# Two transformer layers with three attention kinds and a product-key expert layer

A Trainium2 kernel in raw Bass, and a series of changes to it. Each change is traced through the code, then its result is given.

Each of the `L = 2` layers normalises and modulates the residual `xT`, projects it, runs three kinds of attention, adds the output projection, and then runs an expert layer in a hidden pass and an output pass. The sync engine streams weight blocks through a ring of `RING = 4` slots; the scalar and vector engines scale and split each block except the `mod` ones into two fp16 halves, and the tensor engine multiplies them into the PSUM pairs `pair[0]` to `pair[3]`. The hidden pass borrows `xT` as four staging slots for rows going to `hdram`, while `xdram` holds the residual. The output pass brings hidden rows and gates back group by group into `hid` and `gate`. Counting semaphores alone order the engines and DMAs, for example `inputs_in`, `split_done`, `used`, `gelu_done`, `hid_out` and `olow_done`.

## The inputs

The reference program's inputs, by name, type and shape:

~~~text
x_prompt: float32 [1, 128, 1024]
x_sample: float32 [1, 512, 1024]
cache_a_k: float32 [1, 2, 128, 6, 64]
cache_a_v: float32 [1, 2, 128, 6, 64]
cache_b_k: float32 [1, 2, 128, 4, 2, 32]
cache_b_v: float32 [1, 2, 128, 4, 64]
cache_c_k: float32 [1, 2, 128, 2, 64]
cache_c_v: float32 [1, 2, 128, 2, 64]
c: float32 [1, 1024]
c_ctx: float32 [1024]
w_mod: float32 [2, 1024, 6144]
b_mod: float32 [2, 6144]
norm_g: float32 [2, 2, 1024]
w_in: float32 [2, 1024, 2560]
w_out: float32 [2, 1024, 1024]
na_rpb: float32 [2, 6, 15, 31]
diff_lambda: float32 [2, 4, 32]
diff_subln: float32 [2, 64]
gqa_qk_norm: float32 [2, 2, 64]
peer_wq: float32 [2, 1024, 2048]
peer_keys: float32 [2, 8, 2, 128, 128]
peer_u: float32 [2, 16384, 1024]
peer_v: float32 [2, 16384, 1024]
final_g: float32 [1024]
~~~

## The kernel

This version passes the check below. Parts that the changes do not touch are left out, as marked.

~~~python
import math
from contextlib import ExitStack
import numpy as np
import concourse.bass as bass
from concourse import mybir
F32 = mybir.dt.float32
U32 = mybir.dt.uint32
F16 = mybir.dt.float16
ALU = mybir.AluOpType
ACT = mybir.ActivationFunctionType
AX_X = mybir.AxisListType.X
P = 128
D = 1024
KC = D // P
L = 2
NLAT, NCTX = 512, 128
TOK = NLAT + NCTX
TT = TOK // P
GRID_W, ROWS = 64, NLAT // 64
EPS = 1e-6
NEG = -1.0e30
LOWEST = -3.0e38
CQ, CK, BQ, BK, AQ, AK = 0, 3, 4, 6, 8, 11
NQK = 14
VW = 768
NV = VW // P
NWIN = NQK + NV
B_SCALE = 32.0 ** -0.5
BROWS = 14
HEADS, TOPK, NK = 8, 16, 128
HC = 2 * HEADS
NGROUP, GJ = 16, 8
NU = NGROUP * GJ
UA = 16
EXP_AFTER = 11
NMOD = 48
RING = 4
HSLOT = 4
EXPONENT = 0x7F800000
TOP = 14
TINY = 2.0 ** -100
POSTS = 12
GTOK, GB = 16, 4
GTURNS = P // GTOK
OCHUNKS = (0, 1, 2, 5, 6, 7, 3, 4)
NDESC = NWIN + HC + NU
NRES = KC + NGROUP * KC
OPAIR = (2, 1)
NPROB = 6
LAG_T, LAG_V = 3, 4
GLINKS = 7
CONSTS = [("ident", 128), ("ones", 128), ("pairsum", 128), ("rotB", 128), ("rotC", 128),
          ("iota", 128), ("iota16", 16), ("mask", 64)]
TABLES = [("cosC", 512), ("sinC", 512), ("cosB", 512), ("sinB", 512)]
COLS = [("bmod", L * NMOD), ("gain", L * 2 * KC), ("fgain", KC), ("qkgain", L * 2), ("subln", L)]
def offsets(parts):
    out, at = {}, 0
    for name, n in parts:
        out[name] = at
        at += n
    return out, at
CO, NCONST = offsets(CONSTS)
TO, NTABLE = offsets(TABLES)
FO, NCOLS = offsets(COLS)
def attention_plan():
    maps, items, units = [], [], []
    for kind, chunks in (("A", 3), ("B", 2), ("C", 3)):
        for ch in range(chunks):
            for t in range(TT):
                for hh in range(2):
                    per = 2 if kind == "B" else 1
                    for c in range(per):
                        if kind == "A":
                            q, k, kp, kn, cc = AQ + ch, AK + ch, 64 * hh, 64, 3 + ch
                        elif kind == "B":
                            m = 2 * (2 * ch + hh) + c
                            q, k, kp, kn, cc = BQ + m // 4, BK + m // 4, 32 * (m % 4), 32, 1 + m // 4
# ... lines 78 to 86 left out
MAPS, ITEMS, UNITS = attention_plan()
NMAP, NITEM, NUNIT = len(MAPS), len(ITEMS), len(UNITS)
BY_LAST = {it["last"]: i for i, it in enumerate(ITEMS)}
UNIT_BY_LAST = {ITEMS[u["last"]]["last"]: i for i, u in enumerate(UNITS)}
SCALED = {m: i for i, m in enumerate([m for m, x in enumerate(MAPS) if x["kind"] != "B" or x["c"] == 1])}
MIXED = {i: n for n, i in enumerate([i for i, x in enumerate(ITEMS) if x["kind"] == "B"])}
NSCALED, NMIXED = len(SCALED), len(MIXED)
FIRST_MOD = 16
MOD_IN = [[(l, m) for m in range(FIRST_MOD, NMOD)] + [(l + 1, m) for m in range(FIRST_MOD) if l + 1 < L]
# ... lines 96 to 105 left out
BLOCK = block_plan()
ORDER = list(BLOCK)
SPLIT = {key: i for i, key in enumerate(k for k in ORDER if k[0] != "mod")}
MODS = {key: i for i, key in enumerate(k for k in ORDER if k[0] == "mod")}
SEGMENTS = [(SPLIT["win", 0, 0], SPLIT["win", 0, NWIN - 1]), (SPLIT["wout", 0, 0], SPLIT["win", 1, NWIN - 1]),
            (SPLIT["wout", 1, 0], SPLIT["ex", 1, 2 * NU - 1])]
SPLIT_KEYS = list(SPLIT)
def segment(b):
    return next(x for x in SEGMENTS if x[0] <= b <= x[1])
def ahead(k, seg):
    return seg[0] <= k <= seg[1]
def build(nc, a):
    with ExitStack() as ctx:
        def sb(name, shape, dt=F32):
            return ctx.enter_context(nc.sbuf_tensor(name, shape, dt))
        def sem(name):
            return ctx.enter_context(nc.semaphore(name))
# ... lines 123 to 153 left out
        WORK = 32900
# ... lines 155 to 196 left out
        oneh2 = cand.rearrange("p (t i) -> p t i", i=P)
        hid = [at(i * GJ * TOK, GJ, TOK) for i in range(2)]
        gate = [at((2 + i) * GJ * TOK, GJ, TOK) for i in range(2)]
        hidHL = [at((4 + i) * GJ * TOK, GJ * TOK).bitcast(F16).rearrange("p (s j t) -> p s j t", s=2, j=GJ)
                 for i in range(2)]
        psum = ctx.enter_context(nc.psum_tensor("psum", [P, 8, 512], F32))
        pair = [psum[:, 2 * i:2 * i + 2, :].rearrange("p b n -> p (b n)") for i in range(4)]
        modps = psum[:, 7, 0:L * NMOD * 2].rearrange("p (l m s) -> p l m s", l=L, s=2)
        def con(name, p=P):
            return const[0:p, CO[name]:CO[name] + dict(CONSTS)[name]]
        def tab(name):
            return table[:, TO[name]:TO[name] + 512]
        def col(name, i):
            return cols[:, FO[name] + i:FO[name] + i + 1]
        gdram = nc.dram_tensor("gate_matrix", (P, P, TOK), F32, kind="Internal").ap()
        hdram = nc.dram_tensor("hidden", (P, P, TOK), F32, kind="Internal").ap()
        xdram = nc.dram_tensor("residual", (P, KC, TOK), F32, kind="Internal").ap()
        inputs_in = sem("inputs_in")
        residual_in = sem("residual_in")
        landed = [sem(f"landed{i}") for i in range(RING)]
        mod_used = sem("mod_used")
        bmax_done = sem("bmax_done")
        ball_done = sem("ball_done")
        scale_done = sem("scale_done")
        high_done = sem("high_done")
        split_done = sem("split_done")
        used = sem("used")
        descale_done = sem("descale_done")
        xmax_done = sem("xmax_done")
        xall_done = sem("xall_done")
        xhigh_in = sem("xhigh_in")
        xhigh_done = sem("xhigh_done")
        oscale_done = sem("oscale_done")
        ohigh_done = sem("ohigh_done")
        olow_done = sem("olow_done")
        bpow_done = sem("bpow_done")
        gate_set = sem("gate_set")
# ... lines 234 to 275 left out
        bn_fin = sem("bn_fin")
        wout_added = sem("wout_added")
        keys_in = sem("keys_in")
        keyscore = sem("keyscore")
# ... lines 280 to 285 left out
        onehot = sem("onehot")
        g_mm = [sem(f"g_mm{q}") for q in range(GB)]
        g_evac = [sem(f"g_evac{q}") for q in range(GB)]
        g_stored = sem("g_stored")
        hid_out = [sem(f"hid_out{i}") for i in range(HSLOT)]
        x_out = sem("x_out")
        x_in = sem("x_in")
        g_landed = [sem(f"g_landed{i}") for i in range(2)]
        gelu_done = sem("gelu_done")
        hid_ready = sem("hid_ready")
        y_added = sem("y_added")
        y_ready = sem("y_ready")
        y_stored = sem("y_stored")
        PROJ = NWIN + HC
        NORMS = 2 * L + 1
        ROOTS = 2 + 4 + 2
        def roots(l, i):
            return l * ROOTS + i + 1
        N_INPUTS = 4
        block = ctx.enter_context(nc.Block())
        @block.sync
        def _(sp):
            for dst, src in ((cT[:], a["cT"]), (const[:], a["const"]), (cols[:], a["cols"]),
                             (lam[:], a["lam"].partition_broadcast(P))):
                sp.dma_start(dst, src).then_inc(inputs_in, 16)
            def load(key, src):
                n = BLOCK[key]
                if n >= RING:
                    before = ORDER[n - RING]
                    if before[0] == "mod":
                        sp.wait_ge(mod_used, MODS[before] + 1)
                    else:
                        sp.wait_ge(split_done, SPLIT[before] + 1)
                sp.dma_start(ring[:, n % RING], src).then_inc(landed[n % RING], 16)
            def hidden_pass(l):
                n0, b0 = BLOCK["ex", l, 0], SPLIT["ex", l, 0]
                src = a["expert"][l]
                def store(i, k):
                    sp.wait_ge(gelu_done, i * GJ + (NU * l + k + 1))
                    sp.dma_start(hdram[bass.ds(i * GJ + k, 1)].rearrange("o i t -> i (o t)"),
                                 xT[:, k % HSLOT, :]).then_inc(hid_out[k % HSLOT], 16)
                for k in range(GJ):
                    load(("ex", l, k), src[k])
                    if k == 2:
                        sp.wait_ge(hlow_done, KC * (2 * l + 2))
                        sp.dma_start(xdram, xT[:]).then_inc(x_out, 16)
                with sp.Fori(1, NGROUP) as i:
                    for k in range(GJ):
                        n = n0 + k
                        sp.wait_ge(split_done, i * GJ + (b0 + k - RING + 1))
                        sp.dma_start(ring[:, n % RING], src[i * GJ + k]).then_inc(landed[n % RING], 16)
                        store(i - 1, k)
                return store
            def output_pass(l, store):
                n0, b0 = BLOCK["ex", l, NU], SPLIT["ex", l, NU]
                src = a["expert"][l]
                def inputs(g, b, part):
                    if part == 0:
                        for k in range(HSLOT):
                            sp.wait_ge(hid_out[k], g * 32 + 32 * (NGROUP * l + 1))
                    js = slice(GJ // 2 * (part // 2), GJ // 2 * (part // 2 + 1))
                    dst, src_ = (gate[b], gdram) if part % 2 else (hid[b], hdram)
                    sp.dma_start(dst[:, js, :], src_.rearrange("(g j) i t -> g i j t", j=GJ)[g][:, js, :]
                                 ).then_inc(g_landed[b], 16)
                for k in range(RING):
                    load(("ex", l, NU + k), src[NU + k])
                    store(NGROUP - 1, k)
                    if k == 1:
                        sp.wait_ge(g_stored, 16 * TT * (l + 1))
                        for part in range(4):
                            inputs(0, 0, part)
                for part in range(4):
                    inputs(1, 1, part)
                for k in range(RING, GJ):
                    store(NGROUP - 1, k)
                for k in range(HSLOT):
                    sp.wait_ge(hid_out[k], 32 * NGROUP * (l + 1))
                sp.dma_start(xT[:], xdram).then_inc(x_in, 16)
                for k in range(RING, GJ):
                    load(("ex", l, NU + k), src[NU + k])
                def step(g, b):
                    for k in range(GJ):
                        n = n0 + k
                        sp.wait_ge(split_done, g * GJ + (b0 + k - RING + 1))
                        sp.dma_start(ring[:, n % RING], src[NU + g * GJ + k]).then_inc(landed[n % RING], 16)
                        if k == 0:
                            sp.wait_ge(hid_ready, (g - 1) * 2 + (2 * NGROUP * l + 2))
                        if k < 4:
                            inputs(g + 1, 1 - b, k)
                with sp.Fori(0, (NGROUP - 2) // 2) as i:
                    step(i * 2 + 1, 1)
                    step(i * 2 + 2, 0)
                for k in range(GJ):
                    load(("ex", l, NU + (NGROUP - 1) * GJ + k), src[NU + (NGROUP - 1) * GJ + k])
            for m in range(FIRST_MOD):
                load(("mod", 0, m), a["w_mod"][0, m])
            sp.dma_start(xT[:], a["xT"]).then_inc(residual_in, 16)
            for l in range(L):
                for i in range(NWIN):
                    load(("win", l, i), a["w_in"][l, i])
                for b, m in MOD_IN[l]:
                    load(("mod", b, m), a["w_mod"][b, m])
                for i in range(KC):
                    load(("wout", l, i), a["w_out"][l, i])
                for i in range(HC):
                    load(("wq", l, i), a["w_query"][l, i])
                output_pass(l, hidden_pass(l))
            sp.wait_ge(y_ready, 1)
            sp.dma_start(a["out_yT"], hT[:]).then_inc(y_stored, 16)
            sp.wait_ge(y_stored, 16)
            sp.wait_ge(kv_stored, 16 * 4 * L)
        @block.tensor
        def _(pe):
            def take(b):
                pe.wait_ge(split_done, b + 1)
                return split[:, b % RING]
            def wide(out, lhsT_of, rhs_of, ks, width=TOK):
                for lo, hi_ in ((0, 512), (512, width)):
                    if lo >= hi_:
                        continue
                    for k in range(ks):
                        last = pe.matmul(out[:, lo:hi_], lhsT_of(k), rhs_of(k)[:, lo:hi_],
                                         start=(k == 0), stop=(k == ks - 1))
                return last
            PASSES = ((0, 0), (0, 1), (1, 0))
            def wide3(out, w, x, order=range(KC), ready=None, count=0):
                for lo, hi_ in ((0, 512), (512, TOK)):
                    for s, k in enumerate(order):
                        if ready is not None and lo == 0:
                            pe.wait_ge(ready, count + s + 1)
                        for n, (i, j) in enumerate(PASSES):
                            last = pe.matmul(out[:, lo:hi_], w[:, i, k, :], x[:, j, k, lo:hi_],
                                             start=(s == 0 and n == 0), stop=(s == KC - 1 and n == 2))
                return last
            def mod_block(l, m):
                n = BLOCK["mod", l, m]
                pe.wait_ge(landed[n % RING], 16 * (n // RING + 1))
                w = ring[:, n % RING]
                for k in range(KC):
                    last = pe.matmul(modps[:, l, m, :], w[:, k, :], cT[:, k, :], start=(k == 0), stop=(k == KC - 1))
                last.then_inc(mod_used, 1)
            def norm(ni):
                for c in range(KC):
                    pe.wait_ge(sq_ready, KC * ni + c + 1)
                    for lo, hi_ in ((0, 512), (512, TOK)):
                        last = pe.matmul(pair[0][:, lo:hi_], con("ones"), sq[:, c % 2, lo:hi_],
                                         start=(c == 0), stop=(c == KC - 1))
                    last.then_inc(sum_step, 1)
            def post(l, p):
                if POSTS * l + p > 0:
                    pe.wait_ge(post_fin, POSTS * l + p)
                if p < 4:
                    pe.wait_ge(c_sq, 4 * l + p + 1)
                    wide(pair[2], lambda k: con("pairsum"), lambda k: sq[:, p % 2, :], 1).then_inc(post_mm, 1)
                else:
                    ch = p - 4
                    pe.wait_ge(proj_evac, PROJ * l + ch + 1)
                    rot = con("rotC" if ch < BQ else "rotB")
                    pe.matmul(pair[2][:, 0:NLAT], rot, qk[:, ch, 0:NLAT], start=True, stop=True).then_inc(post_mm, 1)
            def project(l):
                for i in range(NWIN):
# ... lines 447 to 462 left out
            def attention(l):
# ... lines 464 to 467 left out
                for n in range(NMAP + LAG_V):
# ... lines 469 to 483 left out
                    if n - LAG_T in BY_LAST:
# ... lines 485 to 490 left out
                        if i > 0:
                            pe.wait_ge(pt_done, NITEM * l + i)
                        src = prob[:, it["first"] % NPROB, :]
                        for b in range(TT if it["t"] < TT - 1 else 1):
                            last = pe.transpose(pair[2][:, b * P:(b + 1) * P], src[:, b * P:(b + 1) * P], con("ident"))
                        last.then_inc(tr_done, 1)
                    if n - LAG_V in BY_LAST:
# ... lines 498 to 501 left out
                            pe.wait_ge(o_evac, NUNIT * l + it["unit"])
                        out = psum[64 * it["hh"]:64 * it["hh"] + 64, 6, 0:P]
                        vs = slice(it["vcol"], it["vcol"] + 64)
                        pt = probT[:, i % 2, :]
                        if it["t"] < TT - 1:
                            for b in range(TT):
                                last = pe.matmul(out, vN[:, b, vs] if b < TT - 1 else vc[:, vs],
                                                 pt[:, b * P:(b + 1) * P], start=(b == 0), stop=(b == TT - 1))
                        else:
                            last = pe.matmul(out, vN[:, TT - 1, vs], pt[:, 0:P], start=True, stop=True)
                        last.then_inc(pv_done, 1)
                for b in range(2):
                    pe.wait_ge(b_sq, 2 * l + b + 1)
                    wide(pair[b], lambda k: con("pairsum"), lambda k: sq[:, b, :], 1).then_inc(bn_mm, 1)
            def out_projection(l):
                for c in range(KC):
                    if c >= 2:
                        pe.wait_ge(wout_added, KC * l + c - 1)
                    wide3(pair[OPAIR[c % 2]], take(SPLIT["wout", l, c]), oHL, OCHUNKS, None if c else olow_done,
                          KC * l).then_inc(used, 1)
            def queries(l):
                for s in range(HC + 1):
                    if s < HC:
                        if s >= 2:
                            pe.wait_ge(proj_evac, PROJ * l + NWIN + s - 1)
                        wide3(pair[s % 2], take(SPLIT["wq", l, s]), hHL, ready=None if s else hlow_done,
                              count=KC * (2 * l + 1)).then_inc(used, 1)
                    if s >= 1:
                        r = s - 1
                        if r == 0:
                            pe.wait_ge(keys_in, 16 * (l + 1))
                        pe.wait_ge(proj_evac, PROJ * l + NWIN + r + 1)
                        if r >= 2:
                            pe.wait_ge(scores_in, HC * l + r - 1)
                        for t in range(TT):
                            last = pe.matmul(pair[2 + r % 2][:, t * P:(t + 1) * P], qTb[:, r % 2, t * P:(t + 1) * P],
                                             keys[:, r, :], start=True, stop=True)
                        last.then_inc(keyscore, 1)
            def hidden_pass(l):
                b0 = SPLIT["ex", l, 0]
                base = NU * l
                def u_block(i, k):
                    pe.wait_ge(split_done, i * RING + (b0 + k + 1))
                    if not isinstance(i, int) or i * RING + k >= 2:
                        pe.wait_ge(gelu_done, i * RING + (base + k - 1))
                    wide3(pair[k % 2], split[:, (b0 + k) % RING], hHL).then_inc(used, 1)
                for t in range(TT):
                    tile = TT * l + t
                    for k in range(UA):
                        u_block(6 * t + k // RING, k % RING)
# ... lines 552 to 574 left out
            def output_pass(l):
                b0 = SPLIT["ex", l, NU]
                base = NGROUP * KC * l
                def v_group(g, b):
                    pe.wait_ge(hid_ready, g * 2 + (2 * NGROUP * l + 2))
                    for c in range(KC):
                        pe.wait_ge(split_done, g * GJ + (b0 + c + 1))
                        if not isinstance(g, int) or g * KC + c >= 2:
                            pe.wait_ge(y_added, g * KC + (base + c - 1))
                        wide3(pair[2 + c % 2], split[:, (b0 + c) % RING], hidHL[b]).then_inc(used, 1)
                for q in range(GB):
                    pe.wait_ge(g_evac[q], GTURNS * TT * (l + 1) + 1)
                v_group(0, 0)
                with pe.Fori(0, (NGROUP - 2) // 2) as i:
# ... lines 589 to 591 left out
            for q in range(GB):
                pe.sem_inc(g_mm[q], 1)
            pe.wait_ge(inputs_in, 16 * N_INPUTS)
            pe.wait_ge(c_ready, 1)
            for m in range(FIRST_MOD):
# ... lines 597 to 608 left out
        def _(act):
            act.wait_ge(inputs_in, 16 * N_INPUTS)
            act.activation(cexp[:], cT[:], ACT.Exp, scale=-1.0).then_inc(silu_exp, 1)
            act.wait_ge(lam_sum, 1)
            act.activation(lsum[:], lsum[:], ACT.Exp).then_inc(lam_exp, 1)
            def high(b):
                act.wait_ge(scale_done, b + 1)
                if b >= RING:
                    act.wait_ge(used, b - RING + 1)
                n = BLOCK[SPLIT_KEYS[b]]
                act.activation(split[:, b % RING, 0], ring[:, n % RING], ACT.Copy,
                               scale=bscale[:, b % RING:b % RING + 1]).then_inc(high_done, 1)
            def high_at(b0, n0, off, k):
                act.wait_ge(scale_done, off + (b0 + k + 1))
                act.wait_ge(used, off + (b0 + k - RING + 1))
                act.activation(split[:, (b0 + k) % RING, 0], ring[:, (n0 + k) % RING], ACT.Copy,
                               scale=bscale[:, (b0 + k) % RING:(b0 + k) % RING + 1]).then_inc(high_done, 1)
            def slot(b):
                if ahead(b + 2, segment(b)):
                    high(b + 2)
            def norm(ni):
                if ni % 2 == 1:
                    act.wait_ge(wout_added, KC * (ni // 2 + 1))
                elif ni == 0:
                    act.wait_ge(residual_in, 16)
                else:
                    act.wait_ge(y_added, NGROUP * KC * (ni // 2))
                for c in range(KC):
                    if c >= 2:
                        act.wait_ge(sum_step, KC * ni + c - 1)
                    act.activation(sq[:, c % 2, :], xT[:, c, :], ACT.Square).then_inc(sq_ready, 1)
                root(*((ni // 2, 0) if ni % 2 == 0 else (ni // 2, 7)))
                if ni < 2 * L:
                    for c in range(KC):
                        act.wait_ge(xhigh_in, KC * ni + c + 1)
                        act.activation(hHL[:, 0, c, :], y32[:, c, :], ACT.Copy).then_inc(xhigh_done, 1)
            def root(l, i):
                act.wait_ge(var_ready, roots(l, i))
                act.activation(var, var, ACT.Sqrt).then_inc(sd_ready, 1)
            def project(l):
                for i in range(NWIN):
                    b = SPLIT["win", l, i]
                    slot(b)
                    act.wait_ge(used, b + 1)
                    act.wait_ge(descale_done, NDESC * l + i + 1)
                    scale = descale[:, b % RING:b % RING + 1]
                    src = pair[i % 2][:, 0:TOK]
                    if i < NQK:
                        act.activation(qk[:, i, :], src, ACT.Copy, scale=scale).then_inc(proj_evac, 1)
                    else:
                        m = i - NQK
                        act.activation(vN[:, :, m * P:(m + 1) * P], src.rearrange("p (t d) -> p t d", t=TT),
                                       ACT.Copy, scale=scale).then_inc(proj_evac, 1)
                    if 3 <= i < 7:
# ... lines 663 to 669 left out
            def attention(l):
                for n in range(NMAP + LAG_V):
# ... lines 672 to 680 left out
                    if n - LAG_T in BY_LAST:
# ... lines 682 to 684 left out
                        if i >= 2:
                            act.wait_ge(pv_done, NITEM * l + i - 1)
                        act.activation(probT[:, i % 2, 0:w], pair[2][:, 0:w], ACT.Copy).then_inc(pt_done, 1)
                    if n - LAG_V in UNIT_BY_LAST:
                        u = UNIT_BY_LAST[n - LAG_V]
# ... lines 690 to 699 left out
                for n, c in enumerate(OCHUNKS):
# ... lines 701 to 703 left out
                    if c in (3, 4):
                        act.wait_ge(bn_fin, 2 * l + c - 2)
                    act.activation(oHL[:, 0, c, :], oT[:, c, :], ACT.Copy, scale=vscale[:]).then_inc(ohigh_done, 1)
            def out_projection(l):
                for c in range(KC):
                    slot(SPLIT["wout", l, c])
            def queries(l):
                act.wait_ge(kv_stored, 16 * 4 * (l + 1))
                for s in range(HC + 1):
                    if s < HC:
                        b = SPLIT["wq", l, s]
                        slot(b)
                        act.wait_ge(used, b + 1)
                        act.wait_ge(descale_done, NDESC * l + NWIN + s + 1)
                        if s >= 2:
                            act.wait_ge(keyscore, HC * l + s - 1)
                        act.activation(qTb[:, s % 2, :], pair[s % 2][:, 0:TOK], ACT.Copy,
                                       scale=descale[:, b % RING:b % RING + 1]).then_inc(proj_evac, 1)
                    if s >= 1:
                        r = s - 1
                        act.wait_ge(keyscore, HC * l + r + 1)
                        act.activation(scores[:, :, r, :],
                                       pair[2 + r % 2][:, 0:TOK].rearrange("p (t d) -> p t d", t=TT),
                                       ACT.Copy).then_inc(scores_in, 1)
            def hidden_pass(l):
                n0, b0 = BLOCK["ex", l, 0], SPLIT["ex", l, 0]
                def gelu(i, k):
                    high_at(b0, n0, i * RING, k + 2)
                    act.wait_ge(used, i * RING + (b0 + k + 1))
                    act.wait_ge(descale_done, i * RING + (NDESC * l + NWIN + HC + k + 1))
                    if not isinstance(i, int) or 2 * NGROUP * l + i > 0:
                        act.wait_ge(hid_out[k], i * 16 + 32 * NGROUP * l)
                    act.activation(xT[:, k, :], pair[k % 2][:, 0:TOK], ACT.Gelu_apprx_tanh,
                                   scale=descale[:, (b0 + k) % RING:(b0 + k) % RING + 1]).then_inc(gelu_done, 1)
                act.wait_ge(x_out, 16 * (l + 1))
                for t in range(TT):
# ... lines 740 to 748 left out
                    if tile > 0:
                        act.wait_ge(g_stored, 16 * tile)
                    with act.Fori(0, 2) as i:
                        for s4 in range(GTURNS // 2):
# ... lines 753 to 759 left out
                    for q in range(GB):
                        act.wait_ge(g_evac[q], GTURNS * (tile + 1) + 1)
                    act.dma_start(gdram.rearrange("j i t -> i j t")[:, :, t * P:(t + 1) * P], gst).then_inc(g_stored, 16)
                for k in range(GJ):
                    gelu((NU - GJ) // RING + k // RING, k % RING)
            def output_pass(l):
                n0, b0 = BLOCK["ex", l, NU], SPLIT["ex", l, NU]
                def hidden_high(g, b, half):
                    if half == 0:
                        act.wait_ge(hscale_done, g + (NGROUP * l + 1))
                    act.activation(hidHL[b][:, 0, 4 * half:4 * half + 4, :], hid[b][:, 4 * half:4 * half + 4, :],
                                   ACT.Copy, scale=hscale[:, b:b + 1]).then_inc(hhigh_done, 1)
                def step(g, b):
                    for c in range(KC):
                        high_at(b0, n0, g * GJ, c + 2)
                        if c in (4, 5):
                            hidden_high(g + 1, 1 - b, c - 4)
# ... lines 777 to 799 left out
        def _(dve):
            links = [0]
            def link(ins):
                links[0] += 1
                ins.then_inc(dve_chain, 1)
                dve.wait_ge(dve_chain, links[0])
            dve.wait_ge(silu_exp, 1)
            link(dve.tensor_scalar(cexp[:], cexp[:], 1.0, None, ALU.add))
            link(dve.reciprocal(cexp[:], cexp[:]))
            dve.tensor_tensor(cT[:], cT[:], cexp[:], ALU.mult).then_inc(c_ready, 1)
            link(dve.tensor_tensor(lprod[:], lam[:, :, 0:4:2, :], lam[:, :, 1:4:2, :], ALU.mult))
            dve.tensor_reduce(lsum[:], lprod[:], AX_X, ALU.add).then_inc(lam_sum, 1)
            dve.wait_ge(lam_exp, 1)
            link(dve.tensor_tensor(nlam[:], lsum[:, :, 1], lsum[:, :, 0], ALU.subtract))
            for l in range(L):
                init = 0.8 - 0.6 * math.exp(-0.3 * l)
                dve.tensor_scalar(nlam[:, l:l + 1], nlam[:, l:l + 1], -init, None, ALU.add).then_inc(lam_ready, 1)
                dve.tensor_scalar(col("qkgain", 2 * l), col("qkgain", 2 * l), 0.125, None, ALU.mult)
                link(dve.tensor_scalar(col("subln", l), col("subln", l), 1.0 - init, None, ALU.mult))
            def power(pow_, scale, src):
                link(dve.tensor_scalar(pow_.bitcast(U32), src.bitcast(U32), EXPONENT, None, ALU.bitwise_and))
                return dve.tensor_scalar(scale.bitcast(U32), pow_.bitcast(U32), -1.0, float((254 + TOP) << 23),
                                         ALU.mult, ALU.add)
            def tick(nb, turns, k, has=lambda j: True):
                off = turns * RING
                def one(j):
                    return slice(j % RING, j % RING + 1)
# ... lines 827 to 847 left out
            def tick_at(b):
                seg = segment(b)
                k = b + 4
                nb = BLOCK[SPLIT_KEYS[min(k, seg[1])]] - min(k, seg[1])
                tick(nb, 0, k, lambda j: ahead(j, seg))
            def prologue(seg):
                nb = BLOCK[SPLIT_KEYS[seg[0]]] - seg[0]
                for k in range(seg[0], seg[0] + 4):
                    tick(nb, 0, k, lambda j: ahead(j, seg))
            def descales(b, const_=1.0):
                dve.tensor_scalar(descale[:, b % RING:b % RING + 1], bpow[:, b % RING:b % RING + 1], xinv[:],
                                  const_ * 2.0 ** -TOP, ALU.mult, ALU.mult).then_inc(descale_done, 1)
# ... lines 860 to 871 left out
            def root(l, i, ps, n):
                dve.tensor_scalar(var, ps[:, 0:TOK], 1.0 / n, EPS, ALU.mult, ALU.add).then_inc(var_ready, 1)
                dve.wait_ge(sd_ready, roots(l, i))
                link(dve.reciprocal(rs, var))
            def norm(ni):
                l, half = ni // 2, ni % 2
                if ni < 2 * L:
                    m = 3 * KC * half
                    dve.tensor_reduce(xstat[:, 0:1], modT[:, l, m + KC:m + 2 * KC, :].rearrange("p c s -> p (c s)"),
                                      AX_X, ALU.max, apply_absolute_value=True)
                    link(dve.tensor_reduce(xstat[:, 1:2], modT[:, l, m:m + KC, :].rearrange("p c s -> p (c s)"),
                                           AX_X, ALU.max, apply_absolute_value=True))
                    spread(dve.scalar_tensor_tensor(xstat[:, 2:3], xstat[:, 0:1], float(D) ** 0.5, xstat[:, 1:2],
                                                    ALU.mult, ALU.add))
                    link(power(xpow[:], xscale[:], xall[:]))
                    dve.tensor_scalar(xinv[:], xpow[:], 2.0 ** -TOP, None, ALU.mult)
                    dve.tensor_scalar(affine[:, 0], modT[:, l, m + KC:m + 2 * KC, :], xscale[:], None, ALU.mult)
                    link(dve.tensor_scalar(affine[:, 1], modT[:, l, m:m + KC, :], xscale[:], None, ALU.mult))
                dve.wait_ge(sum_step, KC * (ni + 1))
                root(l, 7 if half else 0, pair[0], D)
                if ni == 2 * L:
                    for c in range(KC):
                        last = dve.scalar_tensor_tensor(hT[:, c, :], xT[:, c, :], col("fgain", c), rs,
                                                        ALU.mult, ALU.mult)
                    last.then_inc(y_ready, 1)
                    return
                for c in range(KC + 1):
                    if c < KC:
                        link(dve.tensor_tensor(y32[:, c, :], xT[:, c, :], rs, ALU.mult))
                        for s, (lo, hi_) in enumerate(((0, NLAT), (NLAT, TOK))):
                            last = dve.tensor_scalar(y32[:, c, lo:hi_], y32[:, c, lo:hi_], affine[:, 0, c, s:s + 1],
                                                     affine[:, 1, c, s:s + 1], ALU.mult, ALU.add)
                        last.then_inc(xhigh_in, 1)
                    if c:
                        dve.wait_ge(xhigh_done, KC * ni + c)
                        last = dve.tensor_tensor(hHL[:, 1, c - 1, :], y32[:, c - 1, :], hHL[:, 0, c - 1, :],
                                                 ALU.subtract).then_inc(hlow_done, 1)
            spreads = [0]
            def spread(ins):
                spreads[0] += 1
                ins.then_inc(xmax_done, 1)
                dve.wait_ge(xall_done, spreads[0])
            def project(l):
                for i in range(NWIN):
                    descales(SPLIT["win", l, i], B_SCALE if BQ <= i < BK else 0.125 if AQ <= i < AK else 1.0)
                    tick_at(SPLIT["win", l, i])
                    if i >= 5:
                        posts(l, (i - 5,) if i < 17 else ())
# ... lines 920 to 935 left out
            def attention(l):
# ... lines 937 to 945 left out
                link(power(vpow[:], vscale[:], xall[:]))
                dve.tensor_scalar(vinv[:], vpow[:], 2.0 ** (-2 * TOP), None, ALU.mult).then_inc(oscale_done, 1)
                dve.wait_ge(bias_ready, 6 * (l + 1))
                for n in range(NMAP + 2):
# ... lines 950 to 974 left out
                if l + 1 < L:
                    modulation(l + 1, 0, FIRST_MOD, after)
                for n, c in enumerate(OCHUNKS):
                    if n == 2:
                        for b in range(2):
                            dve.wait_ge(bn_mm, 2 * l + b + 1)
                            root(l, 5 + b, pair[b], 64)
                            dve.scalar_tensor_tensor(oT[:, 3 + b, :], oT[:, 3 + b, :], col("subln", l), rs,
                                                     ALU.mult, ALU.mult).then_inc(bn_fin, 1)
                    dve.wait_ge(ohigh_done, KC * l + n + 1)
                    dve.scalar_tensor_tensor(oHL[:, 1, c, :], oT[:, c, :], vscale[:], oHL[:, 0, c, :],
                                             ALU.mult, ALU.subtract).then_inc(olow_done, 1)
            def gate_scale(c, l, m, b, inv):
                return dve.tensor_scalar(gatecol[:, c % 2], modT[:, l, m + c, :], bpow[:, b % RING:b % RING + 1], inv,
                                         ALU.mult, ALU.mult).then_inc(gate_set, 1)
            def residual_add(ps, c):
                for s, (lo, hi_) in enumerate(((0, NLAT), (NLAT, TOK))):
                    last = dve.scalar_tensor_tensor(xT[:, c, lo:hi_], ps[:, lo:hi_], gatecol[:, c % 2, s:s + 1],
                                                    xT[:, c, lo:hi_], ALU.mult, ALU.add)
                return last
            def out_projection(l):
                for c in range(KC):
                    b = SPLIT["wout", l, c]
                    tick_at(b)
                    gate_scale(c, l, 2 * KC, b, vinv[:])
                    dve.wait_ge(gate_set, NRES * l + c + 1)
                    dve.wait_ge(used, b + 1)
                    residual_add(pair[OPAIR[c % 2]], c).then_inc(wout_added, 1)
            def queries(l):
                for s in range(HC):
                    descales(SPLIT["wq", l, s])
                    tick_at(SPLIT["wq", l, s])
            def u_tick(l, i, k):
                b0 = SPLIT["ex", l, 0]
                tick(BLOCK["ex", l, 0] - b0, i, b0 + k + 4)
            def u_slot(l, i, k):
                descales(SPLIT["ex", l, 0] + k)
                u_tick(l, i, k)
            def top16(src, spare, vals, idx, n, turn):
                for r in range(n):
                    last = dve.max(vals[r][:, 0:8], src[r])
                link(last)
                turn()
                for r in range(n):
                    dve.max_index(idx[r][:, 0:8], vals[r][:, 0:8], src[r])
                    last = dve.match_replace(spare[r], vals[r][:, 0:8], src[r], LOWEST)
                link(last)
                turn()
# ... lines 1023 to 1034 left out
                    def turn():
                        k = next(turns)
                        u_slot(l, 6 * t + k // RING, k % RING)
# ... lines 1038 to 1108 left out
            def output_pass(l):
                b0 = SPLIT["ex", l, NU]
                nb = BLOCK["ex", l, NU] - b0
                def after(g, n):
                    dve.wait_ge(group_chain, g * GLINKS + (NGROUP * GLINKS * l + n))
# ... lines 1114 to 1143 left out
                def step(g, b, turn):
                    for c in range(KC):
                        tick(nb, g * 2, b0 + c + 4)
                        gating(g + 1, 1 - b, turn, c)
                        output(g, b, c)
                def output(g, b, c):
                    if c == 0:
                        after(g, GLINKS)
                    gate_scale(c, l, 5 * KC, b0 + c, hinv[:, b:b + 1])
                    dve.wait_ge(gate_set, g * KC + (NRES * l + KC + c + 1))
                    dve.wait_ge(used, g * KC + (b0 + c + 1))
                    residual_add(pair[2 + c % 2], c).then_inc(y_added, 1)
                for c in range(KC):
                    gating(0, 0, 0, c)
# ... lines 1158 to 1178 left out
        def _(pool):
            def reduce_clamped(dst, src, reduced, count):
                pool.sem_inc(asked, 1)
                pool.partition_all_reduce(dst, src, P, bass.bass_isa.ReduceOp.max).then_inc(reduced, 1)
                pool.wait_ge(reduced, count)
                return pool.tensor_tensor(dst, dst, tiny[:], ALU.add)
            def block_max(b, off=0):
                one = slice(b % RING, b % RING + 1)
                pool.wait_ge(bmax_done, off + (b + 1))
                reduce_clamped(ball[:, one], bmax[:, one], block_reduced, off + (b + 1)).then_inc(ball_done, 1)
            def slot_max(b):
                if ahead(b + 4, segment(b)):
                    block_max(b + 4)
            spreads = [0]
            def spread():
                spreads[0] += 1
                pool.wait_ge(xmax_done, spreads[0])
                reduce_clamped(xall[:], xstat[:, 2:3], x_reduced, spreads[0]).then_inc(xall_done, 1)
            def group_max(l, g):
                pool.wait_ge(gmax_done, g + (NGROUP * l + 1))
                reduce_clamped(gall[:], gmax[:], g_reduced, g + (NGROUP * l + 1)).then_inc(gall_done, 1)
            pool.memset(tiny[:], TINY).then_inc(tiny_set, 1)
            pool.wait_ge(tiny_set, 1)
            pool.wait_ge(inputs_in, 16 * N_INPUTS)
            for l in range(L):
                if l:
# ... lines 1205 to 1226 left out
                for j, (ch, n) in enumerate(((CK, 1), (BK, 2), (AK, 3))):
                    pool.dma_start(a["out_kT"][l, :, (0, 1, 3)[j]:(0, 1, 3)[j] + n],
                                   qk[:, ch:ch + n, NLAT:TOK]).then_inc(kv_stored, 16)
                pool.dma_start(a["out_v"][l], vN[:, TT - 1, :]).then_inc(kv_stored, 16)
                pool.wait_ge(lam_ready, L)
                for n in range(NMAP):
# ... lines 1233 to 1261 left out
def constants():
# ... lines 1263 to 1275 left out
    c["iota"] = np.tile(np.arange(P), (P, 1))
    c["iota16"] = np.tile(np.arange(16), (P, 1))
# ... lines 1278 to 1293 left out
def blocks(w):
    K, M = w.shape
    return w.reshape(K // P, P, M // P, P).transpose(2, 1, 0, 3)
def chunked(v):
    v = v.reshape(*v.shape[:-1], -1, P)
    return np.moveaxis(v, -1, 0)
C_PAIRS = [0, 3, 1, 4, 2, 5]
def kernel(x_prompt, x_sample, cache_a_k, cache_a_v, cache_b_k, cache_b_v, cache_c_k, cache_c_v, c, c_ctx,
# ... lines 1302 to 1343 left out
    for name, v_ in ins.items():
        arrays[name + "_dram"] = np.ascontiguousarray(v_)
        args[name] = nc.dram_tensor(name + "_dram", v_.shape, F32, kind="ExternalInput").ap()
    for name, shape in outs.items():
        args[name] = nc.dram_tensor(name, shape, F32, kind="ExternalOutput").ap()
# ... lines 1349 to 1358 left out
~~~

## The check

Each version is built for the chip and then run in the instruction-level simulator with its race detector on. The run must end, and the outputs must be finite and agree with the reference within bounds. A version can fail by a data race (a PSUM bank conflict among them), a semaphore race, a deadlock, NaN or inf, wrong values, a read of memory that it has not written, or a refusal by the build. The simulator fills memory that was never written with NaN and refuses most reads of bytes that still belong to an earlier tile.

## Change 1, to the kernel above

~~~diff
--- before.py
+++ after.py
@@ -212,7 +212,6 @@
         hdram = nc.dram_tensor("hidden", (P, P, TOK), F32, kind="Internal").ap()
         xdram = nc.dram_tensor("residual", (P, KC, TOK), F32, kind="Internal").ap()
         inputs_in = sem("inputs_in")
-        residual_in = sem("residual_in")
         landed = [sem(f"landed{i}") for i in range(RING)]
         mod_used = sem("mod_used")
         bmax_done = sem("bmax_done")
@@ -301,11 +300,11 @@
         ROOTS = 2 + 4 + 2
         def roots(l, i):
             return l * ROOTS + i + 1
-        N_INPUTS = 4
+        N_INPUTS = 5
         block = ctx.enter_context(nc.Block())
         @block.sync
         def _(sp):
-            for dst, src in ((cT[:], a["cT"]), (const[:], a["const"]), (cols[:], a["cols"]),
+            for dst, src in ((cT[:], a["cT"]), (const[:], a["const"]), (cols[:], a["cols"]), (xT[:], a["xT"]),
                              (lam[:], a["lam"].partition_broadcast(P))):
                 sp.dma_start(dst, src).then_inc(inputs_in, 16)
             def load(key, src):
@@ -379,7 +378,6 @@
                     load(("ex", l, NU + (NGROUP - 1) * GJ + k), src[NU + (NGROUP - 1) * GJ + k])
             for m in range(FIRST_MOD):
                 load(("mod", 0, m), a["w_mod"][0, m])
-            sp.dma_start(xT[:], a["xT"]).then_inc(residual_in, 16)
             for l in range(L):
                 for i in range(NWIN):
                     load(("win", l, i), a["w_in"][l, i])
@@ -629,9 +627,7 @@
             def norm(ni):
                 if ni % 2 == 1:
                     act.wait_ge(wout_added, KC * (ni // 2 + 1))
-                elif ni == 0:
-                    act.wait_ge(residual_in, 16)
-                else:
+                elif ni > 0:
                     act.wait_ge(y_added, NGROUP * KC * (ni // 2))
                 for c in range(KC):
                     if c >= 2:
~~~

The change moves the load of `xT` into the opening DMAs on `inputs_in`, raises `N_INPUTS` to 5, and removes `residual_in` with its wait. Two things are to be checked: whether every first reader of `xT` in `norm(0)`, on the scalar and vector engines, is ordered after the full `inputs_in` count, and whether nothing else uses the bytes of `xT` between that earlier load and `norm(0)`.

The opening loop issues `cT`, `const`, `cols`, `xT` and `lam`, 16 increments each, so `inputs_in` ends at 80, and `N_INPUTS = 5` makes each wait 80. Only all five complete DMAs reach that count. `act.wait_ge(inputs_in, 16 * N_INPUTS)` is the scalar engine's first line, so every `ACT.Square` of `norm(0)` follows it. The vector engine first reads `xT` there in `xT[:, c, :], rs`, behind `dve.wait_ge(sum_step, KC * (ni + 1))`, which is 8. Each `sum_step` is a matmul behind `sq_ready`, which a square raised. Both readers thus stand behind 80. For `ni` of 2 and 4 the branch `elif ni > 0` keeps the `y_added` waits of 128 and 256.

Between the early load and `norm(0)` the mod loads fill `ring`, the mod matmuls write `modps`, and the start-up arithmetic works on `cexp`, `cT`, `lsum`, `nlam` and `cols`. The other writers of `xT` are `residual_add`, `gelu` and the reload from `xdram`; all three belong to stages fed by the output of `norm(0)`. The residual therefore sits untouched until it is squared.

Verdict: it passes the check.

Result: the version passed the check.

## Change 2, on top of change 1

~~~diff
--- before.py
+++ after.py
@@ -45,7 +45,6 @@
 OCHUNKS = (0, 1, 2, 5, 6, 7, 3, 4)
 NDESC = NWIN + HC + NU
 NRES = KC + NGROUP * KC
-OPAIR = (2, 1)
 NPROB = 6
 LAG_T, LAG_V = 3, 4
 GLINKS = 7
@@ -349,10 +348,9 @@
                 for k in range(RING):
                     load(("ex", l, NU + k), src[NU + k])
                     store(NGROUP - 1, k)
-                    if k == 1:
-                        sp.wait_ge(g_stored, 16 * TT * (l + 1))
-                        for part in range(4):
-                            inputs(0, 0, part)
+                sp.wait_ge(g_stored, 16 * TT * (l + 1))
+                for part in range(4):
+                    inputs(0, 0, part)
                 for part in range(4):
                     inputs(1, 1, part)
                 for k in range(RING, GJ):
@@ -515,7 +513,7 @@
                 for c in range(KC):
                     if c >= 2:
                         pe.wait_ge(wout_added, KC * l + c - 1)
-                    wide3(pair[OPAIR[c % 2]], take(SPLIT["wout", l, c]), oHL, OCHUNKS, None if c else olow_done,
+                    wide3(pair[c % 2], take(SPLIT["wout", l, c]), oHL, OCHUNKS, None if c else olow_done,
                           KC * l).then_inc(used, 1)
             def queries(l):
                 for s in range(HC + 1):
@@ -995,7 +993,7 @@
                     gate_scale(c, l, 2 * KC, b, vinv[:])
                     dve.wait_ge(gate_set, NRES * l + c + 1)
                     dve.wait_ge(used, b + 1)
-                    residual_add(pair[OPAIR[c % 2]], c).then_inc(wout_added, 1)
+                    residual_add(pair[c % 2], c).then_inc(wout_added, 1)
             def queries(l):
                 for s in range(HC):
                     descales(SPLIT["wq", l, s])
~~~

The change removes `OPAIR`, so `out_projection` uses `pair[c % 2]` on both engines, and moves the `inputs(0, 0, part)` loads after the `RING` loop. Two things are to be checked: whether `root(l, 5 + b, pair[b], 64)` has read `pair[0]` before the first `wide3` writes it, and whether the stores and loads now ahead of the `g_stored` wait complete without group 0's inputs.

At the end of `attention` the tensor engine writes `pair[0]` and `pair[1]`, raises `bn_mm` and goes on. The vector engine takes `OCHUNKS` in order: `n` of 0 and 1 each raise `olow_done`, and only at `n == 2` does `root(l, 5 + b, pair[b], 64)` read `ps[:, 0:TOK]`, banks 0 and 1 for `pair[0]`. In `out_projection`, `wide3` for `c` of 0 waits for `olow_done` at `KC * l + s + 1`, and its `take` concerns the weights in `split`. Steps `s` of 0 and 1 need only counts 1 and 2, both raised before `root`. Their six matmuls now write columns 0 to 511 of `pair[0]`, bank 0, while `root` may still be reading it. The Trainium skill, "PSUM — Partial Sum Buffer", states that two engines on one bank and quadrant at once collide. `pair[1]` is safe: `c` of 1 follows all eight counts.

The `RING` loop waits on `gelu_done` 121 to 124 and on splits of u blocks 124 to 127, all `hidden_pass` work that needs no group 0 inputs. That place holds; the bank conflict on `pair[0]` decides.

Verdict: it fails with a data race.

Result: the version failed with a data race.

~~~text
PsumBankConflict: PSUM bank conflict (core 0): PE WRITE(psum) and the earlier DVE READ(psum) both use PSUM bank 0, partitions 0-31, and nothing orders them: the earlier instruction is DVE instruction #465 and engine PE is only synchronized with DVE instructions through #463. Two engines may not access one 2048-byte PSUM bank within the same 32-partition quadrant at the same time, reads included and whether or not their bytes overlap (here partitions 0-127 on DVE and 0-127 on PE): the bank is one single-ported RAM per partition and the hardware does not arbitrate. On trn2 the NEFF runs to completion and NRT reports TRAINIUM_NC_ERROR_TYPE_PSUM_COLLISION (NRT_EXEC_COMPLETED_WITH_ERR, code 1004), a colliding read can return corrupted data and a colliding Activation or DVE write is mostly dropped; measured for every pairing of a PE write, an Activation read or write and a DVE read or write in one block, clean across quadrants and across banks. Order the two with a semaphore wait, or put them on different banks. (neuron-cc's scheduler fences such pairs, in a pass concourse does not run; Tile serializes the accesses to each PSUM bank.)
[cut]
~~~

## Change 3, on top of change 1

~~~diff
--- before.py
+++ after.py
@@ -349,10 +349,9 @@
                 for k in range(RING):
                     load(("ex", l, NU + k), src[NU + k])
                     store(NGROUP - 1, k)
-                    if k == 1:
-                        sp.wait_ge(g_stored, 16 * TT * (l + 1))
-                        for part in range(4):
-                            inputs(0, 0, part)
+                sp.wait_ge(g_stored, 16 * TT * (l + 1))
+                for part in range(4):
+                    inputs(0, 0, part)
                 for part in range(4):
                     inputs(1, 1, part)
                 for k in range(RING, GJ):
~~~

The change issues the `g_stored` wait and the four `inputs(0, 0, part)` loads after the `RING` loop of `output_pass` instead of inside it at `k == 1`. Two things are to be checked: whether no engine needs `g_landed[0]` before the sync engine can finish that loop, and whether `hid[0]` and `gate[0]` are free and their `hdram` and `gdram` sources complete when the loads start.

`g_landed[0]` is raised by `inputs(0, 0, part)`, whose buffers `hid[0]` and `gate[0]` serve `gating`, `hidden_high` and, through `hid_ready`, `v_group(0, 0)`, all in `output_pass`. The `RING` loop waits in layer 0 for `gelu_done` 121 to 124 and for splits of u blocks 124 to 127. The gelus of blocks 120 to 123 need `hid_out[k]` at 480, from stores issued in the sync engine's `hidden_pass`. The high half of block 127 is made in the gelu call for block 125; gelu 124 before it needs `hid_out[0]` at 496, which the loop's own store at `k` of 0 supplies. `u_slot` for block 127 ticks `b0 + 131`, and a tick for `b + 4` leaves `b` split, as `out_projection` requires before waiting for `used` at `b + 1`. The loop ends with `hidden_pass` work alone.

The DMAs follow `g_stored` at `16 * TT * (l + 1)`, all five gate stores, and `hid_out[k]` at `32 * (NGROUP * l + 1)`, two stores per slot, rows 0 to 7. The sources are complete. The buffers stay free, because the sync engine has passed every wait of the old place plus two more `gelu_done` counts.

Verdict: it passes the check.

Result: the version passed the check.

## Change 4, on top of change 3

~~~diff
--- before.py
+++ after.py
@@ -300,7 +300,7 @@
         ROOTS = 2 + 4 + 2
         def roots(l, i):
             return l * ROOTS + i + 1
-        N_INPUTS = 5
+        N_INPUTS = 4
         block = ctx.enter_context(nc.Block())
         @block.sync
         def _(sp):
~~~

The change lowers `N_INPUTS` from 5 to 4 while the opening loop on the sync engine still issues five DMAs that increment `inputs_in`. Two things are to be checked: whether a wait for `16 * N_INPUTS` proves that `cT`, `const`, `cols` and `lam` have landed in full, and whether the whole of `xT` is ordered before its reads in `norm(0)`.

The opening loop issues five DMAs, for `cT`, `const`, `cols`, `xT` and `lam`, and each adds 16 to `inputs_in`: 80 in all. `N_INPUTS = 4` makes the waits of the scalar, tensor and Pool engines 64. The Trainium skill, "DMA: Bandwidth & Descriptors", states that each of a DMA's engines reports its own share, and that only the full count means the data has landed. With 80 increments on the way, 64 may be the first four DMAs without `lam`, the last four without `cT`, or parts of all five. The wait does not single out the four inputs it stands for.

`norm(0)` has no wait of its own for the load of `xT`, since the branch reads `elif ni > 0`. Its squares of `xT` rest on the same 64, and the vector engine's reads behind `sum_step` at 8 lead back to those squares. `xT` may be the missing 16, which is a second fault.

The first is met earlier: `act.wait_ge(inputs_in, 16 * N_INPUTS)` opens the scalar engine's program, and the next line reads `cT` for `ACT.Exp`. That wait can pass after different sets of DMAs, which is a race on `inputs_in`.

Verdict: it fails with a semaphore race.

Result: the version failed with a semaphore race.

~~~text
SemaphoreRace: Activation (I-26481) waits for semaphore $100 inputs_in >= 64, which can be met by SP (I-52) (incremented it to 16), SP (I-53) (incremented it to 32), SP (I-54) (incremented it to 48), SP (I-55) (incremented it to 64) and also by SP (I-53) (incremented it to 32), SP (I-54) (incremented it to 48), SP (I-55) (incremented it to 64), SP (I-56) (incremented it to 80): on hardware the wait may pass after either.
~~~
